# A change to a kernel

A Trainium2 kernel in Tile. Each change is traced through the code before it is run; then its result is given, and at the end why.

## The inputs

From the reference program:

~~~python
D_MODEL = 1024
BATCH = 1
SEQ = 512
DEPTH = 2
HEAD_DIM = 64
HEADS_A = 8
VDIM_A = 2 * HEAD_DIM
WIDTH_A = HEADS_A * VDIM_A
DILATED_GROUPS = ((128, 1), (512, 4), (2048, 16))
N_GROUPS_B = 3
HEADS_PER_GROUP_B = 4
HEADS_B = N_GROUPS_B * HEADS_PER_GROUP_B
WIDTH_B = HEADS_PER_GROUP_B * HEAD_DIM
D_FF = 4 * D_MODEL
ROPE_THETA = 500000.0
ROT_FRACTION = 4
Q_BLOCK = 128
EPS = 1e-6
NEG_INF = -1e30
Q_A_COLS = HEADS_A * 2 * HEAD_DIM
K_A_COLS = HEADS_A * 2 * HEAD_DIM
V_A_COLS = HEADS_A * VDIM_A
QKV_B_COLS = HEADS_B * HEAD_DIM
GATE_COLS = 2 * D_MODEL
IN_COLS = Q_A_COLS + K_A_COLS + V_A_COLS + 3 * QKV_B_COLS + GATE_COLS
IN_SPLITS = (
    Q_A_COLS,
    Q_A_COLS + K_A_COLS,
    Q_A_COLS + K_A_COLS + V_A_COLS,
    Q_A_COLS + K_A_COLS + V_A_COLS + QKV_B_COLS,
    Q_A_COLS + K_A_COLS + V_A_COLS + 2 * QKV_B_COLS,
    Q_A_COLS + K_A_COLS + V_A_COLS + 3 * QKV_B_COLS,
)
kernel_name = "hybrid_diffattn_dilated_encoder"
def setup_inputs(seed: int = 0) -> dict:
    key = jax.random.key(seed)
    ks = jax.random.split(key, 20)
    D = D_MODEL
    nrm = lambda k, shape, s: jax.random.normal(k, shape, jnp.float32) * s
    x = nrm(ks[0], (BATCH, SEQ, D), 1.0)
    c = nrm(ks[1], (BATCH, D), 1.0)
    offsets = jax.random.randint(ks[2], (BATCH, 1), 0, 1024, dtype=jnp.int32)
    positions = (jnp.arange(SEQ, dtype=jnp.int32)[None, :] + offsets).astype(jnp.int32)
    return {
        "x": x,
        "c": c,
        "positions": positions,
        "ada_w": nrm(ks[3], (DEPTH, D, 6 * D), D ** -0.5),
        "ada_b": nrm(ks[4], (DEPTH, 6 * D), 0.02),
        "norm_mix_g": 1.0 + nrm(ks[5], (DEPTH, D), 0.02),
        "norm_mlp_g": 1.0 + nrm(ks[6], (DEPTH, D), 0.02),
        "w_in": nrm(ks[7], (DEPTH, D, IN_COLS), D ** -0.5),
        "qk_gain_a": 1.0 + nrm(ks[8], (DEPTH, 2, HEAD_DIM), 0.02),
        "lambda_a": nrm(ks[9], (DEPTH, 4, HEAD_DIM), 0.1),
        "subln_g_a": 1.0 + nrm(ks[10], (DEPTH, VDIM_A), 0.02),
        "qk_gain_b": 1.0 + nrm(ks[11], (DEPTH, 2, HEAD_DIM), 0.02),
        "w_branch_a": nrm(ks[12], (DEPTH, WIDTH_A, D), WIDTH_A ** -0.5),
        "w_branch_b": nrm(ks[13], (DEPTH, WIDTH_B, D), WIDTH_B ** -0.5),
        "gate_bias": nrm(ks[14], (DEPTH, GATE_COLS), 0.02),
        "w_out": nrm(ks[15], (DEPTH, D, D), D ** -0.5),
        "w_mlp_up": nrm(ks[16], (DEPTH, D, D_FF), D ** -0.5),
        "w_mlp_down": nrm(ks[17], (DEPTH, D_FF, D), D_FF ** -0.5),
    }
def setup_inputs(seed=0):
    import zlib
    import numpy as np
    out = dict(_drawn_inputs(seed))
    spreads = {}
    factors = {'norm_mix_g': 8.0,
     'norm_mlp_g': 2.74,
     'qk_gain_a': 8.0,
     'lambda_a': 8.0,
     'subln_g_a': 8.0,
     'qk_gain_b': 8.0,
     'gate_bias': 8.0}
    for name, (base, spread) in spreads.items():
        noise = np.random.default_rng([zlib.crc32(name.encode()), seed]).standard_normal(out[name].shape)
        drawn = base * np.exp(spread * noise) if base else spread * noise
        out[name] = __import__('jax').numpy.asarray(drawn.astype(out[name].dtype))
    for name, factor in factors.items():
        out[name] = (out[name] * factor).astype(out[name].dtype)
    return out
~~~

## The kernel

This version passes the check below.

~~~python
import math
from contextlib import ExitStack
import numpy as np
import concourse.bass as bass
import concourse.tile as tile
from concourse import mybir
from concourse._compat import with_exitstack
F32 = mybir.dt.float32
R32 = mybir.dt.float32r
BF = mybir.dt.bfloat16
I32 = mybir.dt.int32
AF = mybir.ActivationFunctionType
OP = mybir.AluOpType
AX = mybir.AxisListType
DEPTH = 2
D = 1024
NT = 4
KT = 8
HEADS = 8
NFF = 32
FCH = 4
EPS = 1e-6
NEG = -1e30
ROT = 16
THETA = 500000.0
NB_Q = 14
def _pi_parts():
    two_pi = 2.0 * math.pi
    c1 = round(two_pi * 2.0 ** 8) / 2.0 ** 8
    c2 = round((two_pi - c1) * 2.0 ** 19) / 2.0 ** 19
    c3 = two_pi - c1 - c2
    return c1, c2, c3
@with_exitstack
def trunk(ctx, tc, x, c, pos, ada_w, ada_b, g_mix, g_mlp, w_qkv, w_gate, gain_a, gain_b, lam_a,
          subln, w_ba, w_bb, gate_b, w_out, w_up, w_down, out):
    nc = tc.nc
    pool = lambda name, bufs=1, space=bass.MemoryType.SB: ctx.enter_context(
        tc.tile_pool(name=name, bufs=bufs, space=space))
    PS = bass.MemoryType.PSUM
    consts = pool("consts")
    smallp = pool("small", 24)
    bigp = pool("big", 24)
    rawp = pool("raw", 4)
    wp = pool("w", 5)
    halfp = pool("half", 10)
    pp = pool("p", 2)
    sp = pool("scr", 2)
    accp = pool("acc", 2, PS)
    ssp = pool("ss", 3, PS)
    tpp = pool("tp", 2, PS)
    pvp = pool("pv", 1, PS)
    dram = pool("dram", 1, bass.MemoryType.DRAM)
    def nosync(after, before):
        tc.add_manual_dep(after.ins, before.ins.name,
                          mybir.DependencyInfo(mybir.DependencyClass.NoSync,
                                               mybir.DependencyReason.DATA), reason="order")
    small = lambda shape, name: smallp.tile(shape, F32, name=name, tag="s")
    ordered = {"on": False}
    class Ordered:
        def __init__(self, eng):
            self.eng, self.last = eng, None
        def __getattr__(self, name):
            f = getattr(self.eng, name)
            def call(*a, **k):
                ins = f(*a, **k)
                if ordered["on"] and self.last is not None:
                    nosync(ins, self.last)
                self.last = ins
                return ins
            return call
    T_, V_, S_, G_ = Ordered(nc.tensor), Ordered(nc.vector), Ordered(nc.scalar), Ordered(nc.gpsimd)
    matmul = T_.matmul
    transpose = T_.transpose
    big = lambda shape, dt, name: bigp.tile(shape, dt, name=name, tag="big")
    turns = [0]
    def acc(wide=True):
        turns[0] += 1
        if wide and turns[0] % 5 >= 2:
            return ssp.tile([128, 512], F32, name="acc", tag="s")
        return accp.tile([128, 512], F32, name="acc", tag="acc")
    tps = lambda: tpp.tile([128, 4, 128], F32, name="tp", tag="tp")
    cbc = consts.tile([128, D], F32, name="cbc")
    nc.sync.dma_start(cbc, bass.AP(tensor=c.tensor, offset=c.offset, ap=[[0, 128], [1, D]]))
    ii = sp.tile([128, 128], F32, name="ii", tag="sq")
    G_.iota(ii, pattern=[[-1, 128]], base=0, channel_multiplier=1,
                   allow_small_or_imprecise_dtypes=True)
    identr = consts.tile([128, 128], R32, name="identr")
    V_.tensor_scalar(identr, ii, 0.0, None, op0=OP.is_equal)
    ident = identr.bitcast(F32)
    half_neg = consts.tile([128, 8], F32, name="half_neg")
    V_.memset(half_neg, -0.5)
    xr = {}
    def load_x(t, src):
        xt = big([128, D], F32, "xt")
        nc.sync.dma_start(xt, src[t])
        return xt
    modT, nscale, nlam, sg, gb = {}, {}, {}, {}, {}
    for l in range(DEPTH):
        modT[l] = consts.tile([128, 48], F32, name=f"modT{l}")
    silu_i = [S_.activation(cbc, cbc, AF.Silu)]
    adab = {}
    for l in range(DEPTH):
        adab[l] = consts.tile([128, 48], F32, name=f"adab{l}")
        nc.sync.dma_start(adab[l], ada_b[l])
    def ada(l, j):
        raw = rawp.tile([128, D], F32, name="raw", tag="raw")
        nc.sync.dma_start(raw, ada_w[l, j])
        V_.tensor_tensor_reduce(raw, raw, cbc, 1.0, adab[l][:, j:j + 1], OP.mult, OP.add,
                                       modT[l][:, j:j + 1])
    gnorm = {}
    for l in range(DEPTH):
        for m, src in ((0, g_mix), (1, g_mlp)):
            gnorm[l, m] = consts.tile([128, KT], F32, name=f"gn{l}{m}")
            nc.sync.dma_start(gnorm[l, m], src[l])
    post = consts.tile([128, NT], I32, name="post")
    nc.sync.dma_start(post, pos)
    lamt, gaint = {}, {}
    for l in range(DEPTH):
        lamt[l] = sp.tile([128, 4, 64], F32, name="lamt", tag="y")
        nc.sync.dma_start(lamt[l], bass.AP(tensor=lam_a.tensor, offset=lam_a.offset + l * 256,
                                           ap=[[0, 128], [1, 256]]))
        gaint[l] = consts.tile([128, 2, 2, 64], F32, name=f"gain{l}")
        for i, g in enumerate((gain_a, gain_b)):
            nc.sync.dma_start(gaint[l][:, i], bass.AP(tensor=g.tensor, offset=g.offset + l * 128,
                                                      ap=[[0, 128], [1, 128]]))
        sg[l] = consts.tile([128, 1], F32, name=f"sg{l}")
        nc.sync.dma_start(sg[l], subln[l])
        gb[l] = consts.tile([128, 16], F32, name=f"gb{l}")
        nc.sync.dma_start(gb[l], gate_b[l])
    lam_init = {l: 0.8 - 0.6 * math.exp(-0.3 * l) for l in range(DEPTH)}
    for l in range(DEPTH):
        d2 = small([128, 2], "d2")
        lj = sp.tile([128, 2, 64], F32, name="lj", tag="sq")
        lv = lamt[l].rearrange("p (a b) d -> p a b d", b=2)
        V_.tensor_mul(lj, lv[:, :, 0], lv[:, :, 1])
        V_.reduce_sum(d2, lj, axis=AX.X)
        e2 = small([128, 2], "e2")
        silu_i.append(S_.activation(e2, d2, AF.Exp))
        nlam[l] = consts.tile([128, 1], F32, name=f"nlam{l}")
        V_.tensor_sub(nlam[l], e2[:, 1:2], e2[:, 0:1])
        V_.tensor_scalar(nlam[l], nlam[l], -lam_init[l], None, op0=OP.add)
        V_.tensor_scalar(sg[l], sg[l], 1.0 - lam_init[l], None, op0=OP.mult)
    posf = consts.tile([128, NT], F32, name="posf")
    V_.tensor_copy(posf, post)
    inv_freq = (THETA ** (-np.arange(0, ROT, 2) / ROT)).astype(np.float32)
    ang = consts.tile([128, NT, 8], F32, name="ang")
    for i in range(8):
        V_.tensor_scalar(ang[:, :, i], posf, float(inv_freq[i]), None, op0=OP.mult)
    magic = 1.5 * 2.0 ** 23
    kt3 = sp.tile([128, 3, NT, 8], F32, name="kt3", tag="y")
    kk, ka, kb = kt3[:, 0], kt3[:, 1], kt3[:, 2]
    V_.tensor_scalar(kk, ang, 1.0 / (2.0 * math.pi), magic, op0=OP.mult, op1=OP.add)
    V_.tensor_scalar(kk, kk, -magic, None, op0=OP.add)
    V_.tensor_scalar(ka, kk, 1.0 / 2048.0, magic, op0=OP.mult, op1=OP.add)
    V_.tensor_scalar(ka, ka, -magic, 2048.0, op0=OP.add, op1=OP.mult)
    V_.tensor_sub(kb, kk, ka)
    for cp in _pi_parts():
        for kx in (ka, kb):
            V_.scalar_tensor_tensor(ang, kx, -float(cp), ang, op0=OP.mult, op1=OP.add)
    lim = 3.1415925
    V_.tensor_scalar(ang, ang, lim, -lim, op0=OP.min, op1=OP.max)
    sn = consts.tile([128, NT, 8], F32, name="sn")
    cs = consts.tile([128, NT, 8], F32, name="cs")
    silu_i.append(S_.activation(sn, ang, AF.Sin))
    V_.scalar_tensor_tensor(kk, ang, -1.0, ang, op0=OP.mult, op1=OP.min)
    V_.tensor_scalar(kk, kk, math.pi / 2.0, None, op0=OP.add)
    silu_i.append(S_.activation(cs, kk, AF.Sin))
    nsn = consts.tile([128, NT, 8], F32, name="nsn")
    V_.tensor_scalar(nsn, sn, -1.0, None, op0=OP.mult)
    GT = consts.tile([128, NT, 4, 64], F32, name="GT")
    ST = consts.tile([128, NT, 2, 4, 16], F32, name="ST")
    def tables(l):
        g = gaint[l]
        G_.tensor_scalar(g[:, :, 0], g[:, :, 0], 0.125, None, op0=OP.mult)
        g4 = g.rearrange("p a b d -> p (a b) d")
        G_.tensor_copy(GT, g4[:, None].to_broadcast([128, NT, 4, 64]))
        for hf in range(2):
            G_.tensor_mul(
                GT[:, :, :, 8 * hf:8 * hf + 8],
                g4[:, None, :, 8 * hf:8 * hf + 8].to_broadcast([128, NT, 4, 8]),
                cs[:, :, None].to_broadcast([128, NT, 4, 8]))
            for ab in range(2):
                for qk in range(2):
                    G_.tensor_mul(
                        ST[:, :, ab, 2 * qk:2 * qk + 2, 8 * hf:8 * hf + 8],
                        g[:, ab, qk, 8 - 8 * hf:16 - 8 * hf][:, None, None].to_broadcast([128, NT, 2, 8]),
                        (nsn, sn)[hf][:, :, None].to_broadcast([128, NT, 2, 8]))
    mask0 = consts.tile([128, 7, 128], BF, name="mask0")
    mask12 = consts.tile([128, 2, 128], BF, name="mask12")
    def masks():
        ii = sp.tile([128, 128], F32, name="ii", tag="sq")
        G_.iota(ii, pattern=[[-1, 128]], base=0, channel_multiplier=1,
                       allow_small_or_imprecise_dtypes=True)
        mf = pp.tile([128, 7, 128], F32, name="mf", tag="p")
        G_.iota(mf, pattern=[[-1, 7], [-4, 128]], base=3, channel_multiplier=4,
                       allow_small_or_imprecise_dtypes=True)
        V_.scalar_tensor_tensor(mf, mf, -1.0, mf, op0=OP.mult, op1=OP.max)
        V_.tensor_scalar(mask0, mf, 64.0, NEG, op0=OP.is_gt, op1=OP.mult)
        V_.scalar_tensor_tensor(mf[:, 0], ii, -1.0, ii, op0=OP.mult, op1=OP.max)
        V_.tensor_scalar(mask12[:, 0], mf[:, 0], 64.0, NEG, op0=OP.is_gt, op1=OP.mult)
        V_.tensor_scalar(mf[:, 1], ii, 0.25, magic, op0=OP.mult, op1=OP.add)
        V_.tensor_scalar(mf[:, 1], mf[:, 1], -magic, -4.0, op0=OP.add, op1=OP.mult)
        V_.tensor_add(mf[:, 1], mf[:, 1], ii)
        V_.tensor_scalar(mf[:, 1], mf[:, 1], 0.0, -1.0, op0=OP.is_equal, op1=OP.add)
        V_.tensor_scalar(mask12[:, 1], mf[:, 1], -NEG, None, op0=OP.mult)
    def split_w(src, n=1024, scale=None, eng=None):
        raw = rawp.tile([128, 1024], F32, name="raw", tag="raw")
        nc.sync.dma_start(raw[:, :n], src)
        hi = wp.tile([128, 1024], R32, name="wh", tag="wh")
        lo = wp.tile([128, 1024], R32, name="wl", tag="wl")
        if scale is None:
            S_.activation(hi[:, :n], raw[:, :n], AF.Copy)
            (eng or V_).tensor_sub(lo[:, :n], raw[:, :n], hi[:, :n].bitcast(F32))
        else:
            S_.activation(hi[:, :n], raw[:, :n], AF.Copy, scale=scale)
            V_.scalar_tensor_tensor(lo[:, :n], raw[:, :n], scale, hi[:, :n].bitcast(F32),
                                           op0=OP.mult, op1=OP.subtract)
        return hi, lo
    def mm3(o, sh, sl, mh, ml, start, stop):
        matmul(o, sh, mh, start=start, stop=False)
        matmul(o, sh, ml, start=False, stop=False)
        matmul(o, sl, mh, start=False, stop=stop)
    def rsq(o, a, n):
        G_.tensor_scalar(a, a, EPS, None, op0=OP.add)
        G_.tensor_tensor(o, a, half_neg[:, :n], op=OP.pow)
    def norm(l, m, t, xt, aT, hT):
        n = pp.tile([128, D], F32, name="n", tag="p")
        ms = small([128, 1], "ms")
        rs = small([128, 1], "rs")
        S_.activation(n, xt, AF.Square, scale=1.0 / 32.0, accum_out=ms)
        rsq(rs, ms, 1)
        S_.activation(n, xt, AF.Copy, scale=rs)
        bT = modT[l][:, 24 * m:24 * m + 8]
        for q in range(2):
            tp = tps()
            for k in range(4):
                transpose(tp[:, k], n[:, (4 * q + k) * 128:(4 * q + k + 1) * 128], ident)
            h32 = sp.tile([128, 4, 128], F32, name="h32", tag="f512", bufs=6)
            for k in range(4):
                kt = 4 * q + k
                cols = slice(128 * t, 128 * t + 128)
                V_.tensor_scalar(h32[:, k], tp[:, k], aT[:, kt:kt + 1], bT[:, kt:kt + 1],
                                        op0=OP.mult, op1=OP.add)
                S_.activation(hT[kt][:, 0, cols], h32[:, k], AF.Copy)
                V_.tensor_sub(hT[kt][:, 1, cols], h32[:, k], hT[kt][:, 0, cols].bitcast(F32))
    def affine(l, m):
        aT = small([128, KT], "aT")
        sc = modT[l][:, 24 * m + 8:24 * m + 16]
        V_.scalar_tensor_tensor(aT, sc, 1.0, gnorm[l, m], op0=OP.add, op1=OP.mult)
        return aT
    def grow(l, m):
        g = pp.tile([128, D], F32, name="grow", tag="p")
        for q in range(2):
            tp = tps()
            for k in range(4):
                j = 24 * m + 16 + 4 * q + k
                transpose(tp[:, k], modT[l][:, j:j + 1].to_broadcast([128, 128]), ident)
            S_.activation(g[:, 512 * q:512 * q + 512], tp.rearrange("p a b -> p (a b)"), AF.Copy)
        return g
    def qkv(l, p, ab, hT):
        w, kv = [], []
        def load(i):
            w.append(split_w(w_qkv[l, p, i], 768))
        def begin():
            kv.extend([big([128, 2, 512], R32, "q2"), big([128, 2, 512], R32, "k2"),
                       halfp.tile([128, 512], R32, name="kl", tag="half"),
                       halfp.tile([128, NT, 128], F32, name="v", tag="half")])
        def slot(t):
            st = {}
            tk = slice(128 * t, 128 * t + 128)
            def part(k0, k1, f=None):
                if k0 == 0:
                    if t == 0:
                        begin()
                    st["ps"] = acc(False)
                for kt in range(k0, k1):
                    wh, wl = w[kt // 2]
                    cw = slice(384 * (kt % 2), 384 * (kt % 2) + 384)
                    mm3(st["ps"][:, :384], hT[kt][:, 0, tk], hT[kt][:, 1, tk], wh[:, cw], wl[:, cw],
                        kt == 0, kt == KT - 1)
                if k1 == KT and f is not None:
                    f(st["ps"][:, 384:512])
            def post1():
                ps, v = st["ps"], kv[3]
                ps4 = ps[:, :256].rearrange("p (a d) -> p a d", d=64)
                sq = sp.tile([128, 4, 64], F32, name="sq", tag="sq")
                S_.activation(sq, ps4, AF.Square, scale=0.125)
                S_.activation(v[:, t], ps[:, 256:384], AF.Copy)
                ms = small([128, 4], "ms4")
                rs = small([128, 4], "rs4")
                V_.reduce_sum(ms, sq, axis=AX.X)
                rsq(rs, ms, 4)
                y = st["y"] = sp.tile([128, 4, 64], F32, name="y", tag="y")
                g = GT[:, t, 2 * ab:2 * ab + 2][:, :, None].to_broadcast([128, 2, 2, 64])
                V_.tensor_mul(y.rearrange("p (a b) d -> p a b d", b=2),
                              ps4.rearrange("p (a b) d -> p a b d", b=2), g)
                sw = sp.tile([128, 4, 2, 8], F32, name="sw")
                V_.tensor_mul(sw, ps4[:, :, :16].rearrange("p a (h d) -> p a h d", h=2)[:, :, ::-1],
                              ST[:, t, ab].rearrange("p a (h d) -> p a h d", h=2))
                G_.tensor_add(y[:, :, :16], y[:, :, :16], sw.rearrange("p a h d -> p a (h d)"))
                G_.tensor_mul(y, y, rs[:, :, None].to_broadcast([128, 4, 64]))
            def post2():
                y = st["y"]
                T = sp.tile([128, 12, 64], R32, name="T", tag="T", bufs=3)
                S_.activation(T[:, 0:10:3], y, AF.Copy)
                V_.tensor_copy(T[:, 5:9:3], y[:, 2:4])
                V_.tensor_sub(T[:, 1:3], y[:, 0:2], T[:, 0:4:3].bitcast(F32))
                V_.tensor_sub(T[:, 10:12], y[:, 2:4], T[:, 6:10:3].bitcast(F32))
                st["T"] = T.rearrange("p a d -> p (a d)")
            def turn():
                q2, k2, kl, _ = kv
                T = st["T"]
                tp = tps()
                for i, a in enumerate((0, 128, 320, 512)):
                    transpose(tp[:, i].bitcast(R32), T[:, a:a + 128], identr)
                S_.activation(q2[:, :, tk], tp[:, 0:2], AF.Copy)
                S_.activation(k2[:, :, tk], tp[:, 2:4], AF.Copy)
            def turn_kl(o):
                transpose(o.bitcast(R32), st["T"][:, 640:768], identr)
                V_.tensor_copy(kv[2][:, tk], o)
            return {"parts": [lambda f: part(0, 3), lambda f: part(3, 6), lambda f: part(6, 8, f)],
                    "turn": turn, "kl": turn_kl, "post1": post1, "post2": post2}
        return {"kv": kv, "load": load, "slots": [slot(t) for t in range(NT)]}
    last_exp = [None]
    def scores(o, c, qt, kv, ks):
        q2, k2, kl, _ = kv
        matmul(o, q2[:, c, qt], k2[:, c, ks], start=True, stop=False)
        r = slice(64 * c, 64 * c + 64)
        matmul(o, q2[r, c, qt], kl[r, ks], start=False, stop=True)
    def to_T(src, dst):
        tp = tps()
        for t in range(NT):
            transpose(tp[:, t], src[:, t], ident)
        tpf = tp.rearrange("p a b -> p (a b)")
        S_.activation(dst[:, 0], tpf, AF.Copy)
        V_.tensor_sub(dst[:, 1], tpf, dst[:, 0].bitcast(F32))
    def att_a(l, kv, oaT):
        st = {}
        def begin():
            st["pv"] = pvp.tile([128, NT, 128], F32, name="pv", tag="pv")
            st["r"] = small([128, NT, 2], "r0")
        def tile_(t):
            u = {}
            qt = slice(128 * t, 128 * t + 128)
            def score():
                if t == 0:
                    begin()
                nm = small([128, 2], "nm")
                p = u["p"] = pp.tile([128, 2, 512], F32, name="p", tag="p")
                sm = u["sm"] = small([128, 2], "sm")
                ss = [ssp.tile([128, 512], F32, name="s", tag="s") for _ in range(2)]
                for cc in range(2):
                    scores(ss[cc], cc, qt, kv, slice(0, 512))
                    V_.reduce_max(nm[:, cc:cc + 1], ss[cc], axis=AX.X, negate=True)
                    last_exp[0] = S_.activation(p[:, cc], ss[cc], AF.Exp, bias=nm[:, cc:cc + 1],
                                                accum_out=sm[:, cc:cc + 1])
            def mix():
                p, sm, r2 = u["p"], u["sm"], st["r"][:, t]
                V_.reciprocal(r2, sm)
                rho = small([128, 1], "rho")
                V_.scalar_tensor_tensor(rho, sm[:, 0:1], nlam[l], r2[:, 1:2], op0=OP.mult, op1=OP.mult)
                V_.scalar_tensor_tensor(p[:, 0], p[:, 1], rho, p[:, 0], op0=OP.mult, op1=OP.add)
            def turn():
                tp = tps()
                for k in range(4):
                    transpose(tp[:, k], u["p"][:, 0, 128 * k:128 * k + 128], ident)
                u["wT"] = sp.tile([128, 4, 128], F32, name="wT", tag="f512", bufs=6)
                S_.activation(u["wT"], tp, AF.Copy)
            def value():
                for k in range(4):
                    matmul(st["pv"][:, t], u["wT"][:, k], kv[3][:, k], start=k == 0, stop=k == 3)
            def leave():
                pv = st["pv"]
                if t == 0:
                    st["so"] = small([128, NT], "so")
                    st["o"] = sp.tile([128, NT, 128], F32, name="o", tag="f512", bufs=6)
                o = st["o"]
                S_.activation(o[:, t], pv[:, t], AF.Square, scale=st["r"][:, t, 0:1],
                              accum_out=st["so"][:, t:t + 1])
                S_.activation(o[:, t], pv[:, t], AF.Copy)
                if t == NT - 1:
                    after()
            return {"score": (0, score), "mix": (0, mix), "turn": (2, turn), "value": (2, value),
                    "leave": (3, leave)} | ({"out": (4, lambda: to_T(st["o"], oaT))} if t == NT - 1 else {})
        def after():
            r0, so, o = st["r"][:, :, 0], st["so"], st["o"]
            G_.tensor_scalar(so, so, 1.0 / 128.0, EPS, op0=OP.mult, op1=OP.add)
            f = small([128, NT], "f")
            G_.tensor_tensor(f, so, half_neg[:, :NT], op=OP.pow)
            G_.tensor_mul(f, f, r0)
            G_.tensor_mul(o, o, f[:, :, None].to_broadcast([128, NT, 128]))
        return [tile_(t) for t in range(NT)]
    def att_b(kvs, obT):
        st = {}
        def begin():
            st["pv"] = pvp.tile([128, NT, 2, 64], F32, name="pvb", tag="pv")
            st["sum"] = small([128, NT, 2], "sall")
        def tile_(t, hd):
            u = {}
            qt = slice(128 * t, 128 * t + 128)
            hc = slice(64 * hd, 64 * hd + 64)
            def score():
                if t == 0 and hd == 0:
                    begin()
                s0 = ssp.tile([128, 512], F32, name="s0", tag="s")
                s1 = ssp.tile([128, 512], F32, name="s1", tag="s")
                scores(s0, hd, qt, kvs[0], slice(0, 512))
                for g in (1, 2):
                    scores(s1[:, 128 * g - 128:128 * g], hd, qt, kvs[g], qt)
                e = u["e"] = pp.tile([128, 6, 128], F32, name="e", tag="p")
                n1 = small([128, 1], "n1")
                n2 = small([128, 1], "n2")
                V_.tensor_tensor_reduce(
                    e[:, 0:4].rearrange("p a b -> p (a b)"), s0,
                    mask0[:, 3 - t:7 - t].rearrange("p a b -> p (a b)"),
                    -1.0, 1e38, OP.add, OP.min, n1)
                V_.tensor_tensor_reduce(
                    e[:, 4:6].rearrange("p a b -> p (a b)"), s1[:, 0:256],
                    mask12.rearrange("p a b -> p (a b)"), -1.0, n1, OP.add, OP.min, n2)
                last_exp[0] = S_.activation(e, e, AF.Exp, bias=n2, scale=-1.0,
                                                   accum_out=st["sum"][:, t, hd:hd + 1])
            def turn():
                u["wT"] = []
                for a, n in ((0, 4), (4, 2)):
                    tp = tps()
                    for k in range(n):
                        transpose(tp[:, k], u["e"][:, a + k], ident)
                    wt = sp.tile([128, 4, 128], F32, name="wT", tag="f512", bufs=6)
                    S_.activation(wt[:, :n], tp[:, :n], AF.Copy)
                    u["wT"].append(wt)
            def value():
                pv = st["pv"]
                for k in range(4):
                    matmul(pv[:, t, hd], u["wT"][0][:, k], kvs[0][3][:, k, hc], start=k == 0, stop=False)
                for g in (1, 2):
                    matmul(pv[:, t, hd], u["wT"][1][:, g - 1], kvs[g][3][:, t, hc],
                           start=False, stop=g == 2)
            return {"score": (0, score), "turn": (1, turn), "value": (1, value)} | (
                {"leave": (2, after), "out": (3, lambda: to_T(st["o"], obT))}
                if t == NT - 1 and hd == 1 else {})
        def after():
            rb = small([128, NT, 2], "rb")
            V_.reciprocal(rb, st["sum"])
            o = st["o"] = sp.tile([128, NT, 128], F32, name="ob", tag="f512", bufs=6)
            V_.tensor_mul(o.rearrange("p t (a d) -> p t a d", a=2), st["pv"],
                                 rb[:, :, :, None].to_broadcast([128, NT, 2, 64]))
        return [tile_(t, hd) for t in range(NT) for hd in range(2)]
    def proj_T(w, kts, srcT, o=None):
        ps = acc() if o is None else o
        for i, kt in enumerate(kts):
            wh, wl, c0 = w[i]
            cw = slice(c0, c0 + 128)
            mm3(ps, wh[:, cw], wl[:, cw], srcT[kt][:, 0], srcT[kt][:, 1], i == 0, i == len(kts) - 1)
        return ps
    NRAW = 3
    LAG = 2
    AHEAD = 4
    for i in range(16):
        ada(0, (i % 2) * 8 + i // 2)
    tables(0)
    masks()
    for l in range(DEPTH):
        aT = affine(l, 0)
        hT = [big([128, 2, 512], R32, "hT") for _ in range(KT)]
        for t in range(NT):
            if l == 0:
                xr[t] = load_x(t, x)
            norm(l, 0, t, xr[t], aT, hT)
        if l == 0:
            xsrc = x
        else:
            xsrc = x2d
        oaT = [big([128, 2, 512], R32, "oaT") for _ in range(HEADS)]
        obT = [big([128, 2, 512], R32, "obT") for _ in range(2)]
        pieces = [qkv(l, p, int(p < 6), hT) for p in range(NB_Q)]
        gates = {}
        def gate_slot(j, i):
            st = {}
            def load():
                st["w"] = split_w(w_gate[l, 8 * i + j])
            def part(k0, k1):
                if k0 == 0:
                    if i == 0:
                        gates[j] = [halfp.tile([128, 512], F32, name="gate", tag="half") for _ in range(2)]
                    if "w" not in st:
                        load()
                    st["ps"] = acc(j >= NRAW)
                wh, wl = st["w"]
                for kt in range(k0, k1):
                    cw = slice(128 * kt, 128 * kt + 128)
                    mm3(st["ps"], wh[:, cw], wl[:, cw], hT[kt][:, 0], hT[kt][:, 1], kt == 0, kt == KT - 1)
                if k1 == KT:
                    src = st["ps"]
                    if j < NRAW:
                        S_.activation(gates[j][i], src, AF.Copy)
                        src = gates[j][i]
                    st["src"] = src
                    if j >= NRAW:
                        sigmoid()
            def sigmoid():
                ins = S_.activation(gates[j][i], st["src"], AF.Sigmoid,
                                           bias=gb[l][:, 8 * i + j:8 * i + j + 1])
                nosync(ins, last_exp[0])
            return {"parts": [lambda f: part(0, 3), lambda f: part(3, 6), lambda f: part(6, 8)],
                    "sigmoid": sigmoid, "load": load}
        slots = []
        for p in range(NB_Q):
            slots += pieces[p]["slots"]
        gslots = [gate_slot(j, i) for j in range(NRAW) for i in range(2)]
        slots += gslots
        due = {}
        tiles = []
        for hf in range(2):
            kvs = [pieces[3 * hf + g]["kv"] for g in range(3)]
            for k, tl in enumerate(att_b(kvs, obT[hf])):
                tiles.append((12 + LAG + 12 * hf + k // 2, k % 2, tl))
        for h in range(HEADS):
            for k, tl in enumerate(att_a(l, pieces[6 + h]["kv"], oaT[h])):
                tiles.append((28 + LAG + 4 * h + k, 0, tl))
        for at, side, tl in tiles:
            for name, (d, stage) in tl.items():
                due.setdefault((at + d, side, name), []).append(stage)
        nq = 4 * NB_Q
        loads = {}
        for p in range(1, NB_Q):
            for i, (ds, at) in enumerate(((-3, 0), (-1, 1), (-1, 2), (0, 0))):
                loads.setdefault((4 * p + ds, at), []).append(lambda p=p, i=i: pieces[p]["load"](i))
        for k in range(nq, len(slots)):
            loads.setdefault((k - 1, 1), []).append(slots[k]["load"])
        for i in range(4):
            pieces[0]["load"](i)
        ordered["on"] = True
        for k in range(max(len(slots), max(x[0] for x in due) + 1)):
            def run(*names):
                for side, n in names:
                    for f in due.get((k, side, n), []):
                        f()
            def load(at):
                for f in loads.get((k, at), []):
                    f()
            parts = slots[k]["parts"] if k < len(slots) else [lambda f: None] * 3
            if 1 <= k <= nq:
                slots[k - 1]["post1"]()
            run((0, "leave"), (1, "leave"))
            load(0)
            parts[0](None)
            run((0, "turn"), (0, "score"))
            load(1)
            run((0, "mix"))
            if 1 <= k <= nq:
                slots[k - 1]["post2"]()
            parts[1](None)
            load(2)
            run((1, "turn"), (1, "score"))
            kl = None
            if LAG <= k < nq + LAG:
                slots[k - LAG]["turn"]()
                kl = slots[k - LAG]["kl"]
            parts[2](kl)
            if kl is not None and k >= nq:
                kl(tps()[:, 0])
            run((0, "value"), (1, "value"), (0, "out"), (1, "out"))
        ordered["on"] = False
        for g in gslots:
            g["sigmoid"]()
        x1 = {}
        zT = []
        wb = None
        for j in range(KT):
            for jj in range(NRAW if j == 0 else j + AHEAD, min(j + 1 + AHEAD, KT)):
                for i in range(2):
                    for f in gate_slot(jj, i)["parts"]:
                        f(None)
            if l == 0:
                for i in range(4):
                    ada(0, 16 + 4 * j + i)
            gt = gates[j]
            wh, wl = split_w(w_ba[l, j], scale=sg[l])
            psa = proj_T([(wh, wl, 128 * k) for k in range(KT)], range(KT), oaT)
            if j % 4 == 0:
                wb = split_w(w_bb[l, j // 4])
            psb = proj_T([(wb[0], wb[1], 256 * (j % 4) + 128 * k) for k in range(2)], range(2), obT)
            za = sp.tile([128, 512], F32, name="za", tag="f512", bufs=6)
            zb = sp.tile([128, 512], F32, name="zb", tag="f512", bufs=6)
            V_.tensor_mul(za, psa, gt[0])
            V_.tensor_mul(zb, psb, gt[1])
            G_.tensor_add(za, za, zb)
            z = big([128, 2, 512], R32, "zT")
            S_.activation(z[:, 0], za, AF.Copy)
            V_.tensor_sub(z[:, 1], za, z[:, 0].bitcast(F32))
            zT.append(z)
        if l + 1 < DEPTH:
            tables(l + 1)
        gm = grow(l, 0)
        for cc in range(2):
            w = [split_w(w_out[l, cc, i]) for i in range(4)]
            cs_ = slice(512 * cc, 512 * cc + 512)
            for t in range(NT):
                if cc == 0:
                    x1[t] = load_x(t, xsrc)
                ps = acc()
                tk = slice(128 * t, 128 * t + 128)
                for kt in range(KT):
                    wh, wl = w[kt // 2]
                    cw = slice(512 * (kt % 2), 512 * (kt % 2) + 512)
                    mm3(ps, zT[kt][:, 0, tk], zT[kt][:, 1, tk], wh[:, cw], wl[:, cw], kt == 0, kt == KT - 1)
                d = sp.tile([128, 512], F32, name="d", tag="f512", bufs=6)
                V_.tensor_mul(d, ps, gm[:, cs_])
                V_.tensor_add(x1[t][:, cs_], x1[t][:, cs_], d)
        aT = affine(l, 1)
        hT = [big([128, 2, 512], R32, "hF") for _ in range(KT)]
        for t in range(NT):
            norm(l, 1, t, x1[t], aT, hT)
        gf = grow(l, 1)
        if l + 1 < DEPTH:
            x2d = dram.tile([NT, 128, D], F32, name=f"x2d{l}")
        for fc in range(NFF // FCH):
            uT = []
            for f in range(FCH):
                j = fc * FCH + f
                wh, wl = split_w(w_up[l, j])
                ps = acc()
                halves = 2 if j < 3 else 1
                for hv in range(halves):
                    wd = 512 // halves
                    hs = slice(hv * wd, hv * wd + wd)
                    for kt in range(KT):
                        kc = slice(128 * kt, 128 * kt + 128)
                        mm3(ps[:, hs], wh[:, kc], wl[:, kc], hT[kt][:, 0, hs], hT[kt][:, 1, hs],
                            kt == 0, kt == KT - 1)
                r = sp.tile([128, 512], F32, name="r", tag="f512", bufs=6)
                q = sp.tile([128, 512], F32, name="q", tag="f512", bufs=6)
                u = big([128, 2, 512], R32, "uT")
                S_.activation(r, ps, AF.Relu)
                V_.scalar_tensor_tensor(q, ps, 0.0, r, op0=OP.max, op1=OP.mult)
                S_.activation(u[:, 0], q, AF.Copy)
                V_.tensor_sub(u[:, 1], q, u[:, 0].bitcast(F32))
                uT.append(u)
            for cc in range(2):
                w = [split_w(w_down[l, fc, cc, i]) for i in range(2)]
                cs_ = slice(512 * cc, 512 * cc + 512)
                for t in range(NT):
                    ps = acc()
                    tk = slice(128 * t, 128 * t + 128)
                    for f in range(FCH):
                        wh, wl = w[f // 2]
                        cw = slice(512 * (f % 2), 512 * (f % 2) + 512)
                        mm3(ps, uT[f][:, 0, tk], uT[f][:, 1, tk], wh[:, cw], wl[:, cw], f == 0, f == FCH - 1)
                    d = sp.tile([128, 512], F32, name="d", tag="f512", bufs=6)
                    V_.tensor_mul(d, ps, gf[:, cs_])
                    last = fc == NFF // FCH - 1
                    (V_ if last else G_).tensor_add(x1[t][:, cs_], x1[t][:, cs_], d)
                    if last and l == DEPTH - 1:
                        nc.sync.dma_start(out[t, :, cs_], x1[t][:, cs_])
            if l + 1 < DEPTH:
                for i in range(6):
                    ada(l + 1, fc * 6 + i)
        if l + 1 < DEPTH:
            for t in range(NT):
                nc.sync.dma_start(x2d[t], x1[t])
                xr[t] = x1[t]
_ORDER = ["x", "c", "pos", "ada_w", "ada_b", "g_mix", "g_mlp", "w_qkv", "w_gate", "gain_a", "gain_b",
          "lam_a", "subln", "w_ba", "w_bb", "gate_b", "w_out", "w_up", "w_down"]
def _layout(i):
    C = np.ascontiguousarray
    a = {}
    a["x"] = C(np.asarray(i["x"])[0].reshape(128, NT, D).transpose(1, 0, 2))
    a["c"] = C(i["c"])
    a["pos"] = C(np.asarray(i["positions"])[0].reshape(128, NT))
    a["ada_w"] = C(np.asarray(i["ada_w"]).transpose(0, 2, 1)).reshape(DEPTH, 48, 128, D)
    a["ada_b"] = C(np.asarray(i["ada_b"]).reshape(DEPTH, 48, 128).transpose(0, 2, 1))
    a["g_mix"] = C(np.asarray(i["norm_mix_g"]).reshape(DEPTH, KT, 128).transpose(0, 2, 1))
    a["g_mlp"] = C(np.asarray(i["norm_mlp_g"]).reshape(DEPTH, KT, 128).transpose(0, 2, 1))
    w = np.asarray(i["w_in"]).reshape(DEPTH, 4, 2, 128, -1)
    starts = [[o + 256 * g + 128 * hf for o in (3072, 3840, 4608)] for hf in range(2) for g in range(3)]
    starts += [[o + 128 * h for o in (0, 1024, 2048)] for h in range(HEADS)]
    pieces = []
    for st in starts:
        pc = np.concatenate([w[..., s:s + 128] for s in st], axis=-1)
        pieces.append(pc.transpose(0, 1, 3, 2, 4).reshape(DEPTH, 4, 128, 768))
    a["w_qkv"] = C(np.stack(pieces, axis=1))
    def stationary(m):
        dd, k, n = m.shape
        return C(m.reshape(dd, k // 128, 128, n // 128, 128).transpose(0, 3, 2, 1, 4)).reshape(
            dd, n // 128, 128, k)
    def moving(m):
        dd, k, n = m.shape
        return C(m.reshape(dd, k // 256, 2, 128, n // 512, 512).transpose(0, 4, 1, 3, 2, 5)).reshape(
            dd, n // 512, k // 256, 128, 1024)
    a["w_gate"] = stationary(np.asarray(i["w_in"])[:, :, 5376:])
    a["w_ba"] = stationary(np.asarray(i["w_branch_a"]))
    a["w_bb"] = C(stationary(np.asarray(i["w_branch_b"])).reshape(DEPTH, 2, 4, 128, 256)
                  .transpose(0, 1, 3, 2, 4)).reshape(DEPTH, 2, 128, 1024)
    a["w_out"] = moving(np.asarray(i["w_out"]))
    a["w_up"] = stationary(np.asarray(i["w_mlp_up"]))
    wd = moving(np.asarray(i["w_mlp_down"]))
    nf = NFF // FCH
    a["w_down"] = C(wd.reshape(DEPTH, 2, nf, FCH // 2, 128, 1024).transpose(0, 2, 1, 3, 4, 5))
    a["gain_a"] = C(i["qk_gain_a"])
    a["gain_b"] = C(i["qk_gain_b"])
    a["lam_a"] = C(i["lambda_a"])
    a["subln"] = C(np.asarray(i["subln_g_a"]).reshape(DEPTH, 128, 1))
    a["gate_b"] = C(np.asarray(i["gate_bias"]).reshape(DEPTH, 16, 128).transpose(0, 2, 1))
    return a
def kernel(**inputs):
    import concourse.bacc as bacc
    from concourse.bass_utils import run_bass_kernel_spmd
    a = _layout(inputs)
    nc = bacc.Bacc("TRN2", target_bir_lowering=False, num_devices=1, dynamic_dma_scratch_size=1024)
    arrays, args = {}, []
    for name in _ORDER:
        arrays[f"in_{name}"] = a[name]
        args.append(nc.dram_tensor(f"in_{name}", a[name].shape, mybir.dt.from_np(a[name].dtype),
                                   kind="ExternalInput").ap())
    args.append(nc.dram_tensor("out_x", (NT, 128, D), F32, kind="ExternalOutput").ap())
    with tile.TileContext(nc) as tc:
        trunk(tc, *args)
    r = run_bass_kernel_spmd(nc, [arrays], core_ids=[0])
    y = np.asarray(r.results[0]["out_x"])
    return np.ascontiguousarray(y.transpose(1, 0, 2)).reshape(1, 512, D)
~~~

## The check

Each version is built for the chip and then run in the instruction-level simulator with its race detector on. The run must end, and the outputs must be finite and agree with the reference within bounds. A version can fail by a data race, a semaphore race, a deadlock, NaN or inf, wrong values, a read of memory that it has not written, or a refusal by the build. The simulator fills memory that was never written with NaN and refuses most reads of bytes that still belong to an earlier tile. Tile gives a tile its slot at its first write; tiles of one tag take their slots in the order in which the code first writes them, while other ready work may be reordered; a deadlock over slots is found when the kernel is built.

## Change 1, to the kernel above

~~~diff
--- before.py
+++ after.py
@@ -94,24 +94,26 @@
         xt = big([128, D], F32, "xt")
         nc.sync.dma_start(xt, src[t])
         return xt
-    modT, nscale, nlam, sg, gb = {}, {}, {}, {}, {}
+    modT, nlam, sg, gb = {}, {}, {}, {}
     for l in range(DEPTH):
         modT[l] = consts.tile([128, 48], F32, name=f"modT{l}")
-    silu_i = [S_.activation(cbc, cbc, AF.Silu)]
+    S_.activation(cbc, cbc, AF.Silu)
+    for t in range(NT):
+        xr[t] = load_x(t, x)
     adab = {}
     for l in range(DEPTH):
         adab[l] = consts.tile([128, 48], F32, name=f"adab{l}")
         nc.sync.dma_start(adab[l], ada_b[l])
+    gnorm = {}
+    for l in range(DEPTH):
+        for m, src in ((0, g_mix), (1, g_mlp)):
+            gnorm[l, m] = consts.tile([128, KT], F32, name=f"gn{l}{m}")
+            nc.sync.dma_start(gnorm[l, m], src[l])
     def ada(l, j):
         raw = rawp.tile([128, D], F32, name="raw", tag="raw")
         nc.sync.dma_start(raw, ada_w[l, j])
         V_.tensor_tensor_reduce(raw, raw, cbc, 1.0, adab[l][:, j:j + 1], OP.mult, OP.add,
                                        modT[l][:, j:j + 1])
-    gnorm = {}
-    for l in range(DEPTH):
-        for m, src in ((0, g_mix), (1, g_mlp)):
-            gnorm[l, m] = consts.tile([128, KT], F32, name=f"gn{l}{m}")
-            nc.sync.dma_start(gnorm[l, m], src[l])
     post = consts.tile([128, NT], I32, name="post")
     nc.sync.dma_start(post, pos)
     lamt, gaint = {}, {}
@@ -135,7 +137,7 @@
         V_.tensor_mul(lj, lv[:, :, 0], lv[:, :, 1])
         V_.reduce_sum(d2, lj, axis=AX.X)
         e2 = small([128, 2], "e2")
-        silu_i.append(S_.activation(e2, d2, AF.Exp))
+        S_.activation(e2, d2, AF.Exp)
         nlam[l] = consts.tile([128, 1], F32, name=f"nlam{l}")
         V_.tensor_sub(nlam[l], e2[:, 1:2], e2[:, 0:1])
         V_.tensor_scalar(nlam[l], nlam[l], -lam_init[l], None, op0=OP.add)
@@ -161,10 +163,10 @@
     V_.tensor_scalar(ang, ang, lim, -lim, op0=OP.min, op1=OP.max)
     sn = consts.tile([128, NT, 8], F32, name="sn")
     cs = consts.tile([128, NT, 8], F32, name="cs")
-    silu_i.append(S_.activation(sn, ang, AF.Sin))
+    S_.activation(sn, ang, AF.Sin)
     V_.scalar_tensor_tensor(kk, ang, -1.0, ang, op0=OP.mult, op1=OP.min)
     V_.tensor_scalar(kk, kk, math.pi / 2.0, None, op0=OP.add)
-    silu_i.append(S_.activation(cs, kk, AF.Sin))
+    S_.activation(cs, kk, AF.Sin)
     nsn = consts.tile([128, NT, 8], F32, name="nsn")
     V_.tensor_scalar(nsn, sn, -1.0, None, op0=OP.mult)
     GT = consts.tile([128, NT, 4, 64], F32, name="GT")
@@ -258,7 +260,19 @@
             S_.activation(g[:, 512 * q:512 * q + 512], tp.rearrange("p a b -> p (a b)"), AF.Copy)
         return g
     def qkv(l, p, ab, hT):
-        w, kv = [], []
+        w, kv, sts = [], [], []
+        def outer(kt):
+            if kt == 0:
+                begin()
+                for t in range(NT):
+                    pool_, tag = ((ssp, "s"), (ssp, "s"), (ssp, "s"), (accp, "acc"))[t]
+                    sts[t]["ps"] = pool_.tile([128, 512], F32, name="acc", tag=tag)
+            wh, wl = w[kt // 2]
+            cw = slice(384 * (kt % 2), 384 * (kt % 2) + 384)
+            for t in range(NT):
+                tk = slice(128 * t, 128 * t + 128)
+                mm3(sts[t]["ps"][:, :384], hT[kt][:, 0, tk], hT[kt][:, 1, tk], wh[:, cw], wl[:, cw],
+                    kt == 0, kt == KT - 1)
         def load(i):
             w.append(split_w(w_qkv[l, p, i], 768))
         def begin():
@@ -267,6 +281,7 @@
                        halfp.tile([128, NT, 128], F32, name="v", tag="half")])
         def slot(t):
             st = {}
+            sts.append(st)
             tk = slice(128 * t, 128 * t + 128)
             def part(k0, k1, f=None):
                 if k0 == 0:
@@ -320,7 +335,7 @@
                 V_.tensor_copy(kv[2][:, tk], o)
             return {"parts": [lambda f: part(0, 3), lambda f: part(3, 6), lambda f: part(6, 8, f)],
                     "turn": turn, "kl": turn_kl, "post1": post1, "post2": post2}
-        return {"kv": kv, "load": load, "slots": [slot(t) for t in range(NT)]}
+        return {"kv": kv, "load": load, "outer": outer, "slots": [slot(t) for t in range(NT)]}
     last_exp = [None]
     def scores(o, c, qt, kv, ks):
         q2, k2, kl, _ = kv
@@ -455,17 +470,46 @@
     NRAW = 3
     LAG = 2
     AHEAD = 4
-    for i in range(16):
-        ada(0, (i % 2) * 8 + i // 2)
+    def first_norm():
+        nT = [big([128, 2, 512], F32, "nT") for _ in range(4)]
+        for t in range(NT):
+            ms = small([128, 1], "ms")
+            rs = small([128, 1], "rs")
+            n = pp.tile([128, D], F32, name="n", tag="p")
+            S_.activation(n, xr[t], AF.Square, scale=1.0 / 32.0, accum_out=ms)
+            rsq(rs, ms, 1)
+            V_.tensor_scalar(n, xr[t], rs, None, op0=OP.mult)
+            for q in range(2):
+                tp = tps()
+                for k in range(4):
+                    transpose(tp[:, k], n[:, (4 * q + k) * 128:(4 * q + k + 1) * 128], ident)
+                for i in range(2):
+                    S_.activation(nT[2 * q + i][:, :, 128 * t:128 * t + 128], tp[:, 2 * i:2 * i + 2], AF.Copy)
+        return nT
+    def first_piece(nT, hT, piece):
+        aT = small([128, KT], "aT")
+        for kt in range(KT):
+            ada(0, kt)
+            ada(0, 8 + kt)
+            if kt % 2 == 0:
+                piece["load"](kt // 2)
+            V_.scalar_tensor_tensor(aT[:, kt:kt + 1], modT[0][:, 8 + kt:9 + kt], 1.0,
+                                    gnorm[0, 0][:, kt:kt + 1], op0=OP.add, op1=OP.mult)
+            h32 = sp.tile([128, 512], F32, name="h32", tag="f512", bufs=6)
+            V_.tensor_scalar(h32, nT[kt // 2][:, kt % 2], aT[:, kt:kt + 1], modT[0][:, kt:kt + 1],
+                             op0=OP.mult, op1=OP.add)
+            S_.activation(hT[kt][:, 0], h32, AF.Copy)
+            V_.tensor_sub(hT[kt][:, 1], h32, hT[kt][:, 0].bitcast(F32))
+            piece["outer"](kt)
+    nT = first_norm()
     tables(0)
     masks()
     for l in range(DEPTH):
-        aT = affine(l, 0)
         hT = [big([128, 2, 512], R32, "hT") for _ in range(KT)]
-        for t in range(NT):
-            if l == 0:
-                xr[t] = load_x(t, x)
-            norm(l, 0, t, xr[t], aT, hT)
+        if l > 0:
+            aT = affine(l, 0)
+            for t in range(NT):
+                norm(l, 0, t, xr[t], aT, hT)
         if l == 0:
             xsrc = x
         else:
@@ -522,15 +566,26 @@
                 due.setdefault((at + d, side, name), []).append(stage)
         nq = 4 * NB_Q
         loads = {}
-        for p in range(1, NB_Q):
+        for p in range(1 + (l == 0), NB_Q):
             for i, (ds, at) in enumerate(((-3, 0), (-1, 1), (-1, 2), (0, 0))):
                 loads.setdefault((4 * p + ds, at), []).append(lambda p=p, i=i: pieces[p]["load"](i))
         for k in range(nq, len(slots)):
             loads.setdefault((k - 1, 1), []).append(slots[k]["load"])
-        for i in range(4):
-            pieces[0]["load"](i)
+        done = 0
+        if l == 0:
+            done = NT
+            first_piece(nT, hT, pieces[0])
+            for i in range(4):
+                pieces[1]["load"](i)
+        else:
+            for i in range(4):
+                pieces[0]["load"](i)
+        post_at, turn_at = {}, {}
+        for k in range(nq):
+            post_at.setdefault(k + 1 if k >= done else done + k // 2, []).append(slots[k])
+            turn_at.setdefault(k + LAG if k >= done else done + (k + 2) // 2, []).append(slots[k])
         ordered["on"] = True
-        for k in range(max(len(slots), max(x[0] for x in due) + 1)):
+        for k in range(done, max(len(slots), max(x[0] for x in due) + 1)):
             def run(*names):
                 for side, n in names:
                     for f in due.get((k, side, n), []):
@@ -539,26 +594,26 @@
                 for f in loads.get((k, at), []):
                     f()
             parts = slots[k]["parts"] if k < len(slots) else [lambda f: None] * 3
-            if 1 <= k <= nq:
-                slots[k - 1]["post1"]()
+            for sl in post_at.get(k, []):
+                sl["post1"]()
             run((0, "leave"), (1, "leave"))
             load(0)
             parts[0](None)
             run((0, "turn"), (0, "score"))
             load(1)
             run((0, "mix"))
-            if 1 <= k <= nq:
-                slots[k - 1]["post2"]()
+            for sl in post_at.get(k, []):
+                sl["post2"]()
             parts[1](None)
             load(2)
             run((1, "turn"), (1, "score"))
-            kl = None
-            if LAG <= k < nq + LAG:
-                slots[k - LAG]["turn"]()
-                kl = slots[k - LAG]["kl"]
-            parts[2](kl)
-            if kl is not None and k >= nq:
-                kl(tps()[:, 0])
+            due_t = turn_at.get(k, [])
+            for sl in due_t:
+                sl["turn"]()
+            inline = len(due_t) == 1 and k < nq
+            parts[2](due_t[0]["kl"] if inline else None)
+            for sl in due_t if not inline else []:
+                sl["kl"](tps()[:, 0])
             run((0, "value"), (1, "value"), (0, "out"), (1, "out"))
         ordered["on"] = False
         for g in gslots:
~~~

### Trace

1. The diff, in order.
- Setup: `nscale` and `silu_i` go. Four `load_x(t, x)` calls move up (pool `big`, tag `big`, 24 slots), and the `gnorm` loads move above `ada`.
- `qkv`: `outer(kt)` is new. It opens four PSUM tiles (three `ssp` tag `s`, one `accp` tag `acc`) and runs one `kt` for all four token tiles. `sts` collects each slot's `st`.
- `first_norm` and `first_piece` are new: four `nT` tiles in `big`, `n` in `pp`, `h32` under `f512`, `aT`, `ms` and `rs` under `s` of `smallp`.
- Layer head: `affine` and `norm` run only for `l > 0`.
- Loads: in layer 0, piece 1 leaves the table and is loaded after `first_piece`.
- `post_at` and `turn_at` replace `k - 1` and `k - LAG`, and the loop starts at `done`.
- Loop body: several `post1`, `post2`, `turn` and `kl` may run in one trip (tags `y`, `sq`, `sw`, `T`, `tp`).

2. Names and early reads. `load_x` and `xr` stand above the moved loop. `gnorm[0, 0]` is filled by its DMAs before `first_piece`. `modT[0][:, kt]` and `[:, 8 + kt]` are written by `ada(0, kt)` and `ada(0, 8 + kt)` in the same trip that reads them. Columns 16 to 31 still come from `ada(0, 16 + 4 * j + i)`, with 24 to 47 to be checked: j runs 0 to 7, so the range is 16 to 47, as before. Every read column has a writer.

3. `first_norm` layout. `nT[2 * q + i][:, :, cols]` gets `tp[:, 2 * i:2 * i + 2]`, that is transposed blocks 4q+2i and 4q+2i+1. `first_piece` reads `nT[kt // 2][:, kt % 2]`: kt=5 gives `nT[2]`, half 1, which is q=1, i=0, block 5. The last, kt=7, gives `nT[3]`, half 1, block 7. Indices agree. ScalarE and VectorE access to these PSUM and SBUF operands is legal.

4. `outer` PSUM. Are groups mixed in one bank? Each of the four tiles is [128, 512] fp32, 2 KiB, so one bank each. Starts with `kt == 0` clear bits of separate banks, and the four groups stay open across kt safely; the Trainium skill's PSUM page confines a first matmul's clear to the bank holding its output. `ssp` has three slots and `accp` two, so all four are available. No trouble here.

5. Slots of `big` up to the loop: 4 `xt`, 4 `nT`, 8 `hT` make 16 of 24. `q2` and `k2` take slots only at their first write in `turn`. `xt` is done after `first_norm`. Fits. Weights: `wh` and `wl` have 5 slots. Piece 0 takes 4, all read by `outer` before the loop; piece 1's four then need three of them back, and `ordered` is still off, with the readers earlier in code. Those waits end.

6. Now the schedule tables for l=0, with `done = 4`. `post_at` key: k=0 gives 4+0=4; k=1 gives 4; k=2 gives 5; k=3 gives 5; k=4 satisfies `k >= done` and gives k+1=5; k=5 gives 6. So trip 4 posts slots 0 and 1, trip 5 posts slots 2, 3 and 4, trip 6 posts slot 5. `turn_at`: slots 0 and 1 at 5, slots 2 and 3 at 6, slot 4 at 4+2=6, slot 5 at 7. For l=1, `done = 0`, which leaves one post per trip as before.

7. Question: do three posts in one trip fit the scratch pool? `sp = pool("scr", 2)`, and `y = st["y"] = sp.tile([128, 4, 64], F32, name="y", tag="y")` names no `bufs`, so tag `y` has two slots. The body is now two loops: every `post1` first, every `post2` later.
 Trip 4: `post1` of 0 and 1 take both slots (y0, y1), `post2` of 0 and 1 read them for the last time, through `T`. Both then come free.
 Trip 5: `post1(2)` takes one slot, `post1(3)` the other. `post1(4)` first writes y4 with `V_.tensor_mul(y.rearrange(...), ...)` and needs y2's slot back.

8. When is y2 released? Its readers include `V_.tensor_copy(T[:, 5:9:3], y[:, 2:4])` and two `V_.tensor_sub` in `post2(2)`. These stand after all three `post1` in trip 5. Could the scheduler hoist them above y4's multiply? `ordered["on"] = True` precedes the loop, and `Ordered.call` does `nosync(ins, self.last)`, chaining each VectorE instruction to the previous one. So the copy for slot 2 must follow the y4 multiply on VectorE, while the y4 multiply cannot have a slot until that copy is done. This is a closed cycle with no other free slot; earlier users of the tag (`lamt`, `kt3`) only occupied the same two.

9. The same shape on `T`, tag `T`, `bufs=3`: trip 4 writes T0 and T1, trip 5's `post2` writes T2, T3, T4 before `turn(0)` and its `kl`. T3 is first written by ScalarE and needs T0. T0 is released only by `kl(0)`, which follows `turn(0)` and `turn(1)`; those fill both `tp` slots, whose emptying `S_.activation(q2...)` is chained behind T3's ScalarE write. A second cycle, later in the code.

10. Others, briefly. `sq` and `sw` are consumed inside their own `post1`, so two slots suffice. The PSUM of slot 3 in `accp` is read in trip 5's `post1(3)`, ahead of `parts[0]` of slot 5, so that alone would proceed. Slots 0 to 3 never run `parts`, and their sums come from `outer`.

11. Weighing: the y4 cycle at trip 5 of layer 0 holds for every permitted order, since VectorE order is fixed and the tag has two slots. It is met when slots are assigned, ahead of any run. The `T` cycle adds a second. No race or value fault precedes it. The forecast is a deadlock over slots found by the build.

Verdict before the run: it deadlocks (chance of passing: 4 in 100).

### Result

The version deadlocked.

~~~text
DeadlockException: Deadlock detected!
Tile raw_963 (needed by I-964, InstDMACopy from kernel.py::210) is waiting for a slot of tag 'raw' (without tag= or offset=, a tile's tag is its name) of pool 'raw' (bufs=4); all of that tag's slots are held by raw_681, raw_845, raw_865, raw_900.
Tile y_675 (needed by I-676, InstTensorTensor from kernel.py::65) is waiting for a slot of tag 'y' (without tag= or offset=, a tile's tag is its name) of pool 'scr' (bufs=2); all of that tag's slots are held by y_647, y_661.
Tile T_702 (needed by I-703, InstActivation from kernel.py::65) is waiting for a slot of tag 'T' (without tag= or offset=, a tile's tag is its name) of pool 'scr' (bufs=3); all of that tag's slots are held by T_614, T_619, T_697.
Tile tp_741 (needed by I-742, InstMatmult from kernel.py::65) is waiting for a slot of tag 'tp' (without tag= or offset=, a tile's tag is its name) of pool 'tp' (bufs=2); all of that tag's slots are held by tp_721, tp_728.
If the tiles on a line above must be live at the same time, raise bufs= for their tag or give some of them another tag.
  line 771, in kernel: with tile.TileContext(nc) as tc:
~~~

## Trying a fix

Steps 7 to 9 found both cycles: y_675 is y4 behind y_647 and y_661; T_702 is T3 behind T_614, T_619 and T_697. SBUF, counted near 223 of 224 KiB, has no room for more slots, so the early posts and turns need spreading.

~~~diff
--- before.py
+++ after.py
@@ -583,6 +583,6 @@
         post_at, turn_at = {}, {}
         for k in range(nq):
-            post_at.setdefault(k + 1 if k >= done else done + k // 2, []).append(slots[k])
-            turn_at.setdefault(k + LAG if k >= done else done + (k + 2) // 2, []).append(slots[k])
+            post_at.setdefault(k + 1 if k >= done else done + max(k - 1, 0), []).append(slots[k])
+            turn_at.setdefault(k + LAG if k >= done else done + max(k - 1, 0), []).append(slots[k])
         ordered["on"] = True
         for k in range(done, max(len(slots), max(x[0] for x in due) + 1)):
~~~

Posts become 0, 1 in trip 4; 2, 4 in trip 5; 3, 5 in trip 6, so `y` needs two slots. Turns are 0, 1; then 2; then 3, 4, so `T` peaks at three, in trip 6. Slot 3 keeps one `accp` bank until trip 6, while slot 5 reuses slot 4's. Each `tp` tile is emptied before the next pair needs it. No memory is added. The remaining risk is a later fault that the deadlock hid. Chance of passing: 88 in 100.

The patched version passed the check.

The pass confirms that spreading the early posts and turning them in their own trips lets every tile have a slot and keeps the values right; the patched version was not run on a chip. It cures the fault for the check. It gives up the trip between an early slot's post and its turn, and holds slot 3's `accp` bank one trip longer. Pairing each `post1` with its `post2` would mend `y` alone. Neither changed line was tested alone.

## Why change 1 failed

The rule, from `nosync(ins, self.last)` and the message, is that an engine kept in code order cannot free a slot behind an instruction that waits for it. Before the change, one post per trip, with its turn in the next trip, protected `y` and `T`: no trip brought more than one new tile of either tag. The `raw` line is likely a consequence, loads whose readers are stuck.

On a chip. The build stops while the instructions are being ordered, so no program exists and nothing reaches a chip.

The trace in hindsight. The forecast was right. Steps 6 to 9 decided it, and both cycles that they name appear in the message.

Recounted: the failing post keys for slots 0 to 5 are 4, 4, 5, 5, 5, 6 and the turn keys 5, 5, 6, 6, 6, 7; `big` holds 16 of 24 slots before the loop; `ada` fills columns 16 to 47 later. In the patched version the post keys are 4, 4, 5, 6, 5, 6 and the turn keys 4, 4, 5, 6, 6, 7.

The failing version never ran, so its values were not tested. The patched version keeps `first_norm`, `first_piece` and `outer` unchanged, and its pass covers them.

To carry over. When a change batches several stages into one trip of a loop whose engines are chained in code order, count at every first write of a tag that tile and the tiles of the tag, those of earlier trips included, whose last use comes later in the code. More of them than `bufs` is a deadlock where the engines' order keeps the last use that would free a slot behind that write.
